# A change to a kernel

A Trainium2 kernel in raw Bass. Each change is traced through the code before it is run; then its result is given, and at the end why.

## The inputs

From the reference program:

~~~python
D_MODEL = 1024
BATCH = 1
SEQ = 128
DEPTH = 2
DEC_BATCH = 1
DEC_SEQ = 256
PAST_LEN = 128
GRID_W = 64
HEAD_DIM = 64
N_Q_HEADS = 8
N_KV_HEADS = 2
GROUP = N_Q_HEADS // N_KV_HEADS
ATT_W = N_Q_HEADS * HEAD_DIM
KV_W = N_KV_HEADS * HEAD_DIM
N_FREQ = HEAD_DIM // 4
ROPE_THETA = 10000.0
CONV_W = 512
POOL_W = 512
POOL_SIZES = (2, 4, 8, 16)
POOL_GROUPS = 4
POOL_GC = POOL_W // POOL_GROUPS
N_BRANCH = 4
BRANCH_W = 512
D_FF = -(-(8 * D_MODEL) // (3 * 256)) * 256
BLOCK = 128
WINDOW = 128
EPS = 1e-6
NEG = -1e30
kernel_name = "hybrid_diffusion_prefix_trunk_step"
_drawn_inputs = setup_inputs
def setup_inputs(seed: int = 0) -> dict:
    key = jax.random.key(seed)
    ks = jax.random.split(key, 32)
    n = lambda k, s, sc: jax.random.normal(k, s, jnp.float32) * sc
    n_in = 2 * ATT_W + 4 * KV_W + 3 * CONV_W + POOL_W + N_BRANCH * D_MODEL
    cshape = (DEC_BATCH, DEPTH, PAST_LEN, N_KV_HEADS, HEAD_DIM)
    return {
        'x_prompt': n(ks[0], (BATCH, SEQ, D_MODEL), 1.0),
        'x_sample': n(ks[1], (DEC_BATCH, DEC_SEQ, D_MODEL), 1.0),
        'cache_k_attn': n(ks[2], cshape, 1.0),
        'cache_v_attn': n(ks[3], cshape, 1.0),
        'cache_k_win': n(ks[4], cshape, 1.0),
        'cache_v_win': n(ks[5], cshape, 1.0),
        'c': n(ks[6], (DEC_BATCH, D_MODEL), 1.0),
        'c_ctx': n(ks[7], (D_MODEL,), 1.0),
        'w_mod': n(ks[8], (DEPTH, D_MODEL, 6 * D_MODEL), 0.5 * D_MODEL ** -0.5),
        'b_mod': n(ks[9], (DEPTH, 6 * D_MODEL), 0.01),
        'g_mix': 1.0 + n(ks[10], (DEPTH, D_MODEL), 0.02),
        'g_ffn': 1.0 + n(ks[11], (DEPTH, D_MODEL), 0.02),
        'w_in': n(ks[12], (DEPTH, D_MODEL, n_in), D_MODEL ** -0.5),
        'gq_attn': 1.0 + n(ks[13], (DEPTH, HEAD_DIM), 0.02),
        'gk_attn': 1.0 + n(ks[14], (DEPTH, HEAD_DIM), 0.02),
        'gq_win': 1.0 + n(ks[15], (DEPTH, HEAD_DIM), 0.02),
        'gk_win': 1.0 + n(ks[16], (DEPTH, HEAD_DIM), 0.02),
        'sink_win': n(ks[17], (DEPTH, N_Q_HEADS), 0.5),
        'conv_w': n(ks[18], (DEPTH, 3, CONV_W), 3 ** -0.5),
        'pool_w': n(ks[19], (DEPTH, POOL_GROUPS, POOL_GC, POOL_GC), POOL_GC ** -0.5),
        'pool_scale': 1.0 + n(ks[20], (DEPTH, POOL_W), 0.1),
        'w_branch': n(ks[21], (DEPTH, N_BRANCH, BRANCH_W, D_MODEL), BRANCH_W ** -0.5),
        'w_out': n(ks[22], (DEPTH, D_MODEL, D_MODEL), D_MODEL ** -0.5),
        'w_gate_up': n(ks[23], (DEPTH, D_MODEL, 2 * D_FF), D_MODEL ** -0.5),
        'w_down': n(ks[24], (DEPTH, D_FF, D_MODEL), D_FF ** -0.5),
    }
def setup_inputs(seed=0):
    import zlib
    import numpy as np
    out = dict(_drawn_inputs(seed))
    spreads = {}
    factors = {'cache_k_attn': 6.536,
     'cache_v_attn': 5.238,
     'cache_k_win': 5.266,
     'cache_v_win': 4.307,
     'b_mod': 3.164,
     'g_mix': 2.835,
     'g_ffn': 7.342,
     'gq_attn': 8.0,
     'gk_attn': 2.848,
     'gq_win': 8.0,
     'gk_win': 2.725,
     'sink_win': 8.0,
     'pool_scale': 2.87}
    for name, (base, spread) in spreads.items():
        noise = np.random.default_rng([zlib.crc32(name.encode()), seed]).standard_normal(out[name].shape)
        drawn = base * np.exp(spread * noise) if base else spread * noise
        out[name] = __import__('jax').numpy.asarray(drawn.astype(out[name].dtype))
    for name, factor in factors.items():
        out[name] = (out[name] * factor).astype(out[name].dtype)
    return out
~~~

## The kernel

This version passes the check below. Parts that the changes do not touch are left out, as marked.

~~~python
from contextlib import ExitStack
import numpy as np
import concourse.bass as bass
import concourse.mybir as mybir
P = 128
F32 = mybir.dt.float32
F32R = mybir.dt.float32r
ALU = mybir.AluOpType
ACT = mybir.ActivationFunctionType
AXX = mybir.AxisListType.X
DEPTH = 2
D = 1024
DC = D // P
T_LAT, T_CTX = 256, 128
T = T_LAT + T_CTX
TT = T // P
# ... lines 17 to 28 left out
EPS = 1e-6
# ... lines 30 to 36 left out
LOOKAHEAD = 3
RING = 4
# ... lines 39 to 41 left out
V_BMOD, V_GMIX, V_GFFN, V_CONV, V_PSC, V_GAIN = 0, 48, 56, 64, 76, 80
NV = 84
NVX = NV + 4
M_SH1, M_SC1, M_G1, M_SH2, M_SC2, M_G2 = range(0, 48, 8)
K_ID, K_PERM, K_HEAD, K_MEAN = 0, 128, 256, 258
NK_FIRST = 260
K_MASK, K_COS, K_SIN, K_EDGE = 260, 516, 772, 1028
NK = 1028 + 128
# ... lines 50 to 83 left out
def plan():
    units, slab_of = [], []
    def add(kind, indices, K, slab):
# ... lines 87 to 130 left out
    for i, at in reversed(list(enumerate((6, 7, 7, 7, 8, 9, 10, 11, 12, 13)))):
# ... lines 132 to 166 left out
    for x, at in enumerate((2, 4, 6, 8, 10, 12)):
# ... lines 168 to 181 left out
        at = base["down"] + 1 + 2 * (x - 20)
# ... lines 183 to 196 left out
def packed(arrays):
    w = np.zeros((DEPTH, S, P, SLAB), np.float32)
    for l in range(DEPTH):
        for s, what in enumerate(SLABS):
# ... lines 201 to 203 left out
            elif kind == "pair":
                rows = arrays["w_in"][l].reshape(DC, P, -1).transpose(1, 0, 2)
# ... lines 206 to 208 left out
            elif kind == "heads":
                rows = arrays["w_branch"][l, what[1]].reshape(2, 4, 64, D).transpose(0, 2, 1, 3).reshape(P, 4, D)
# ... lines 211 to 219 left out
    mod = arrays["w_mod"].reshape(DEPTH, DC, P, 24, 256).transpose(0, 3, 2, 1, 4).reshape(DEPTH, 24, P, SLAB)
# ... lines 221 to 224 left out
assert U % RING == 0 and S % RING == 0
class Signal:
    def __init__(self, sem, per_layer, before=0, step=1):
        self.sem, self.per_layer, self.before, self.step = sem, per_layer, before, step
    def __call__(self, l, k):
        return self.sem, (l * self.per_layer + (k + self.before + 1)) * self.step
class Steps:
    def __init__(self, sem, sizes, name):
        self.sem, self.sizes, self.name = sem, sizes, name
# ... lines 234 to 246 left out
def program(nc, io, sizes):
    with ExitStack() as ctx:
        base = (nc.sbuf_base + 63) // 64 * 64
        top = base
        def place(name, shape, dt=F32, at=None):
            nonlocal top
            size = (2 if dt == mybir.dt.bfloat16 else 4) * int(np.prod(shape[1:]))
            size = (size + 31) // 32 * 32
            if at is None:
                at, top = top, top + size
            place.end = at + size
            return nc.alloc_sbuf_tensor_at(name, shape, dt, offset=at)
        raw = place("raw", [P, RING, SLAB])
        w_hi = place("w_hi", [P, RING, DC * P], F32R)
        w_lo = place("w_lo", [P, RING, DC * P], F32R)
# ... lines 262 to 266 left out
        G = top
# ... lines 268 to 273 left out
        Z = G + 2 * 16 * T * 4
        merged = place("merged", [P, DC, T], at=Z)
        gate_t = place("gate_t", [P, 4, T], at=Z + DC * T * 4)
# ... lines 277 to 286 left out
        pin = place("pin", [P, 2, PL], at=Z)
        ps_a = place("ps_a", [P, PL], at=place.end)
        ps_b = place("ps_b", [P, PL], at=place.end)
        cz = place("cz", [P, ZL], at=place.end)
        cy = place("cy", [P, 2, ZL - 1], at=place.end)
        cu = place("cu", [P, 2, T], at=place.end)
        cgb = place("cgb", [P, 2, T], at=place.end)
# ... lines 294 to 299 stand in the diff
        cond_sg = place("cond_sg", [2 * DC, 2, P], at=place.end)
        start_w = place("start_w", [P, 4, SLAB], at=place.end)
        assert place.end <= Z
        q_at = top
        q_hi = place("q_hi", [P, 8, T], F32R)
        q_lo = br_lo[:, 8:16, :]
        x_sq = place("x_sq", [P, 2, T], at=q_at)
        x_acc = place("x_acc", [P, T], at=place.end)
        k_hi = place("k_hi", [P, 2, PAST + T], F32R)
        vals = place("vals", [P, 2, 1 + TT, KVW])
# ... lines 310 to 320 left out
        cond_all = place("cond_all", [P, 2, D], at=q_at + 3 * T * 4)
        mod_t = place("mod_t", [P, 2, D], at=place.end)
        unread = place("unread", [P, D], mybir.dt.bfloat16, at=place.end)
# ... lines 324 to 330 left out
        const = place("const", [P, NK])
        cond = place("cond", [P, DC, 32])
        cond_t = place("cond_t", [P, 2, 2 * DC], at=A0 + 4096)
        vec_all = place("vec_all", [P, DEPTH, NVX])
        vec = place("vec", [P, NVX])
# ... lines 336 to 340 left out
        sink = place("sink", [P, DEPTH, NQ])
        nsink = place("nsink", [P, NQ])
        st = place("st", [P, 80])
        exponent = place("exponent", [P, 1])
        mod_sums = place("mod_sums", [P, 6, 2, 2])
        dot_sums = mod_sums[:, 0, :, :]
        q_rs = place("q_rs", [P, 10, 2 * TT])
        assert top <= nc.sbuf_usable_end, (top, nc.sbuf_usable_end)
        x_ms, x_rs = st[:, 0:3], st[:, 4:7]
# ... lines 350 to 355 stand in the diff
            return ctx.enter_context(nc.psum_tensor(name, shape, F32))
        bank = psum("bank", [P, RING, 512])
        sc = psum("sc", [P, 2, 512])
        tr = psum("tr", [P, 2, 512])
        def signal(name, per_layer, before=0, step=1):
            return Signal(ctx.enter_context(nc.semaphore(name)), per_layer, before, step)
        slab_in = [signal(f"slab_in{s}", S // RING, step=32) for s in range(RING)]
        start_in = [signal(f"start_in{s}", 0, step=32) for s in range(6)]
        mod_in = [signal(f"mod_in{s}", 0, step=32) for s in range(2)]
        late_in = [signal(f"late_in{s}", 1, step=32) for s in range(4)]
        dot_in = [signal(f"dot_in{s}", 0, step=16) for s in range(2)]
        cond_in = signal("cond_in", 0, step=16)
        cond_stored = signal("cond_stored", 0, step=16)
        tail_in = [signal(f"tail_in{s}", 0, step=32) for s in range(3)]
        unit_done = signal("unit_done", U, before=RING)
        x_stat = signal("x_stat", 2)
# ... lines 372 to 389 left out
        turned = signal("turned", 0)
# ... lines 391 to 411 left out
        x_squared = signal("x_squared", 16, before=8)
        ff_tanh = signal("ff_tanh", FC)
        ff_hi = signal("ff_hi", FC)
        cond_tanh = signal("cond_tanh", 0)
        lo_ready = signal("lo_ready", U, before=8)
        vec_ready = signal("vec_ready", 1)
        x_ms_ready = signal("x_ms_ready", 2)
# ... lines 419 to 449 left out
        x_ready = signal("x_ready", 16, before=8)
        ff_prod = signal("ff_prod", FC)
        ff_split = signal("ff_split", FC)
        evicted = signal("evicted", 0)
# ... lines 454 to 458 left out
        x_summed = signal("x_summed", 14, before=7)
        pads_zeroed = signal("pads_zeroed", 2)
        merge_done = signal("merge_done", 24)
        window_sums = signal("window_sums", 4)
        pool_step = ctx.enter_context(nc.semaphore("pool_step"))
# ... lines 464 to 470 stand in the diff
        kv_stored = signal("kv_stored", 1, step=16 * 4)
        y_stored = signal("y_stored", 0, step=16)
        block = ctx.enter_context(nc.Block())
        def load_vector(engine, k):
            rows = [
                (V_BMOD, 48, io["b_mod"]), (V_GMIX, 8, io["g_mix"]), (V_GFFN, 8, io["g_ffn"]),
                (V_CONV, 12, io["conv_w"]), (V_PSC, 4, io["pool_scale"]),
            ]
            if k < 5:
                r, n, src = rows[k]
                src = src.rearrange("l a (k p) -> (a k) l p", p=P) if k == 3 else src.rearrange("l (k p) -> k l p", p=P)
                engine.dma_start(vec_raw[r:r + n, :, :], src).then_inc(vectors_in.sem, 16)
            elif k < 9:
                g = k - 5
                src = io[("gq_attn", "gk_attn", "gq_win", "gk_win")[g]].unsqueeze(1).unsqueeze(0)
                engine.dma_start(vec_raw[V_GAIN + g:V_GAIN + g + 1, :, :].rearrange("a l (r c) -> a l r c", r=2),
                                 src.broadcast_to([1, DEPTH, 2, HD])).then_inc(vectors_in.sem, 16)
            else:
                src = io["sink_win"].rearrange("l h -> (l h)").unsqueeze(0)
                engine.dma_start(sink[:, :, :].rearrange("p l h -> p (l h)"), src.broadcast_to([P, DEPTH * NQ]))\
                    .then_inc(vectors_in.sem, 16)
        tail_bank = [sc[:, 0, :], sc[:, 1, :], tr[:, 1, :]]
        tail_slab = [tail_h0[:, :], tail_h1[:, :], tail_w[:, :]]
        tail_row = [next_row[:, 0, :], next_row[:, 1, :], mod_row[:, 0, :]]
        start_bank = [bank[:, 3, :], tr[:, 1, :], sc[:, 0, :], sc[:, 1, :]]
# ... lines 496 to 506 left out
        def attn_bank(i):
            n = len(attention_step(i)[1])
            return tr[:, 0, 512 - P * n:512].rearrange("p (c q) -> p c q", c=n)
# ... lines 510 to 513 left out
        late_bank = [sc[:, 0, :], sc[:, 1, :], tr[:, 1, :], bank[:, (N_F + 3) % RING, :]]
        late_w = [mod_w[:, 0, :], mod_w[:, 1, :], late_w0[:, :], late_w1[:, :]]
        late_row = [mod_row[:, 0, :], mod_row[:, 1, :], next_row[:, 0, :], next_row[:, 1, :]]
        cond_row = nc.dram_tensor("cond_row", (2, D), F32, kind="Internal").ap()
        def run_hooks(engine, l, n, it, hook, takes, mid):
# ... lines 519 to 523 left out
            if following:
                with engine.If(l < DEPTH - 1):
# ... lines 526 to 529 left out
        def load_mod(engine, w, l, at, done):
            rows = io["w_mod_pack"][l, at].rearrange("a p c -> p (a c)")
            for part in (slice(SLAB // 2, SLAB), slice(0, SLAB // 2)):
                engine.dma_start(w[:, part], rows[:, part]).then_inc(done, 16)
        def weights_of(n, to):
            u = UNITS[n]
            K, j, slot = u["K"], u["part"], u["slab"] % RING
            if u["shape"] == "pair":
                dst = to[:, n % RING, :].rearrange("p (k g c) -> p k g c", k=DC, g=2)
                return dst, raw[:, slot, :].rearrange("p (k g i c) -> p k g i c", k=DC, g=2, i=2)[:, :, :, j, :]
            dst = to[:, n % RING, 0:K * P].rearrange("p (k c) -> p k c", k=K)
            return dst, raw[:, slot, 0:K * 2 * P].rearrange("p (k c) -> p k c", k=K)[:, :, P * j:P * j + P]
        @block.sync
        def _(sp):
            def slab(l, s, it=0, per=0):
                slot = s % RING
                layer = l % DEPTH if s < 2 and not isinstance(l, int) else l
                before, wrap = (s - RING) % S, U if s < RING else 0
                sp.wait_ge(*lo_ready(l, LAST_UNIT[before] - wrap + it * (2 * per)))
                dst, done = raw[:, slot, :], slab_in[slot].sem
                half = slab_width(s) // 2
                at = bass.ds(s + it * per, 1) if per else slice(s, s + 1)
                rows = io["w_pack"][layer, at].rearrange("a p c -> p (a c)")
                for part in (slice(0, half), slice(half, 2 * half)):
                    sp.dma_start(dst[:, part], rows[:, part]).then_inc(done, 16)
# ... lines 555 to 565 stand in the diff
                g = start_group(k)
                load_mod(sp, start_slot(k), 0, slice(g, g + 1), start_in[k % 6].sem)
            sp.dma_start(const[:, NK_FIRST:], io["const"][:, NK_FIRST:]).then_inc(loaded_all.sem, 16)
            sp.wait_ge(*cond_row_ready(0, 0))
            sp.dma_start(cond_row.rearrange("c (k p) -> (c k) p", p=P), cond_sg[:, 1, :]).then_inc(cond_stored.sem, 16)
            a0, a1 = UNITS[N_AC]["slab"], UNITS[N_O]["slab"]
            f1, d0 = UNITS[N_F + 4]["slab"], UNITS[N_D]["slab"]
            assert (a1 - a0) == 16 and (d0 - f1) == 20
            stores = UNITS[N_P + 8]["slab"]
            with sp.Fori(0, DEPTH) as l:
                for s in range(2, a0):
                    if s == stores:
                        for m, name in enumerate(("attn", "win")):
# ... lines 579 to 582 left out
                            sp.dma_start(io["v_" + name][0, l].rearrange("t h c -> t (h c)"), vals[:, m, TT, :])\
                                .then_inc(kv_stored.sem, 16)
                    slab(l, s)
                with sp.Fori(0, 2) as it:
                    for s in range(a0, a0 + 8):
                        slab(l, s, it, 8)
                for s in range(a1, f1):
                    slab(l, s)
                with sp.Fori(0, 5) as it:
                    for s in range(f1, f1 + 4):
                        slab(l, s, it, 4)
                for s in range(d0, S):
                    slab(l, s)
                with sp.If(l < DEPTH - 1):
                    slab(l + 1, 0)
                    slab(l + 1, 1)
            for k in range(2 * TT):
                t, half = k // 2, slice(D // 2 * (k % 2), D // 2 * (k % 2) + D // 2)
                sp.wait_ge(*result_out[k % 2](0, t))
                to = io["y_sample"][0, P * t:P * t + P, half] if t < 2 else io["y_prompt"][0, :, half]
                sp.dma_start(to, tok[:, t, half]).then_inc(y_stored.sem, 16)
            sp.wait_ge(*kv_stored(DEPTH - 1, 0))
            sp.wait_ge(*y_stored(0, 2 * TT - 1))
        @block.tensor
        def _(pe):
            def parts(n, k):
                K = UNITS[n]["K"]
                a = slice(k * P, k * P + P)
                return w_hi[:, n % RING, a], w_lo[:, n % RING, a]
# ... lines 612 to 629 left out
            def out_bank(n):
                u = UNITS[n]
                b = (u["i"] % 4) if u["kind"] == "down" else n % RING
                return bank[:, b, 0:T]
# ... lines 634 to 654 left out
            def statistics(l, which):
                pe.wait_ge(*x_summed(l, 7 * which - 1))
                pe.wait_ge(*x_squared(l, 8 * which - 1))
                for t in range(TT):
                    part = slice(P * t, P * t + P)
                    pe.matmul(tr[:, 0, t:t + 1], x_acc[:, part], const[:, K_MEAN:K_MEAN + 1], start=True, stop=False)
                    ins = pe.matmul(tr[:, 0, t:t + 1], x_sq[:, 1, part], const[:, K_MEAN:K_MEAN + 1], start=False, stop=True)
                ins.then_inc(x_stat.sem, 1)
# ... lines 663 to 681 left out
            def hook(l, what, i, it):
                if what == "mod":
# ... lines 684 to 687 left out
                    mod_matmul(sc[:, slot, :], mod_w[:, slot, :], mod_sum.sem)
                elif what == "sel":
                    pe.wait_ge(*mod_row_ready(0, mod_index(i, it)))
                    mod_turn(sc[:, i % 2, :], mod_row[:, i % 2, :], mod_col.sem)
# ... lines 692 to 699 left out
                elif what == "rnorm":
                    pe.wait_ge(*q_rs_ready(l, i))
                    claim(0)
                    for t in range(TT):
                        for g in range(2):
                            c = 2 * t + g
                            ins = pe.matmul(tr[64 * g:64 * g + 64, 0, P * t:P * t + P],
# ... lines 707 to 709 left out
                elif what == "vt":
                    pe.wait_ge(*v_copied(l, i))
                    claim(0)
                    for t in range(TT):
                        ins = pe.transpose(tr[:, 0, P * t:P * t + P], v_t[:, i, P * t:P * t + P], ident)
                    ins.then_inc(v_turned.sem, 1)
                    reader[0] = v_ready(l, i)
                elif what == "kout":
                    pe.wait_ge(*k_ready(l, i))
                    claim(0)
                    pe.transpose(tr[:, 0, 0:P], q_mix[:, i, CTX], ident).then_inc(k_turned.sem, 1)
                    reader[0] = k_out_ready(l, i)
                elif what == "cache":
                    pe.wait_ge(*past_in(l, 0))
                    claim(0)
                    pe.transpose(tr[:, 0, 0:P], k_past[:, i, :], ident).then_inc(past_turned.sem, 1)
                    reader[0] = past_split(l, i)
                elif what == "scores":
# ... lines 728 to 734 left out
                    for n, c in enumerate(cs):
                        for r, (q_, k_) in enumerate(((q_lo, k_hi[:, m, :]), (q_hi, k_lo[m]), (q_hi, k_hi[:, m, :]))):
                            for g in range(2):
                                a = slice(64 * g, 64 * g + 64)
                                ins = pe.matmul(sc[:, g, nk * n:nk * n + nk], q_[a, 4 * m + c, P * t:P * t + P], k_[a, ks],
                                                start=r == 0, stop=r == 2)
                    ins.then_inc(scores.sem, 1)
                elif what == "probsT":
# ... lines 743 to 745 left out
                    for g in range(2):
                        for b in range(3 if attention_step(i)[2] < 2 else 2):
                            ins = pe.transpose(tr[:, g, P * b:P * b + P], prob[:, i % 2, g, P * b:P * b + P], ident)
                    ins.then_inc(probs_turned.sem, 1)
                    reader[0] = reader[1] = probs_t_ready(l, i)
                elif what == "attn":
# ... lines 752 to 758 left out
                    for n in range(len(cs)):
                        to = slice(512 - P * (len(cs) - n), 512 - P * (len(cs) - n) + P)
                        for b, v in enumerate(tiles):
                            for g in range(2):
                                ins = pe.matmul(tr[64 * g:64 * g + 64, 0, to], vals[:, m, v, 64 * g:64 * g + 64],
                                                prob_t[:, i % 2, g, b + n, :], start=b == 0, stop=v == tiles[-1])
                    ins.then_inc(attn_out.sem, 1)
                elif what == "pool":
# ... lines 767 to 769 left out
                    pe.wait_ge(*lo_ready(l, n + 4))
                    for to, at in ((LAT, 16), (CTX, 32 + T_LAT)):
                        ins = pe.matmul(bank[:, n % RING, to], pw[:, i, :], pin[:, i % 2, at:at + to.stop - to.start],
                                        start=True, stop=True)
                    ins.then_inc(pooled.sem, 1)
# ... lines 775 to 811 stand in the diff
                    three_units(0, N_Q, lambda k: h_ready(0, k), range(2 * j - 2, 2 * j))
            three_units(0, N_Q, lambda k: h_ready(0, k), range(6, 8))
            with pe.Fori(0, DEPTH) as l:
                reader.clear()
                reader[1] = tail_ready(l, -1)
# ... lines 817 to 836 left out
                def late(x):
                    pe.wait_ge(*late_in[x](l, 0))
                    if x == 3:
                        pe.wait_ge(*x_ready(l, 7))
# ... lines 841 to 843 left out
                statistics(l, 1)
# ... lines 845 to 863 left out
                with pe.If(l < DEPTH - 1):
# ... lines 865 to 869 left out
                    statistics(l + 1, 0)
# ... lines 871 to 876 left out
            pe.wait_ge(*x_ready(DEPTH - 1, 15))
            for k in range(2 * TT):
                if k >= RING:
                    pe.wait_ge(*result_out[k % 2](0, (k - RING) // 2))
                for c in range(4):
                    ins = pe.transpose(bank[:, k % RING, P * c:P * c + P],
                                       x[:, 4 * (k % 2) + c, P * (k // 2):P * (k // 2) + P], ident)
                ins.then_inc(turned.sem, 1)
        @block.scalar
        def _(act):
            def split(l, n, it=0, per=0):
                u = UNITS[n]
                s = u["slab"]
                act.wait_ge(*slab_in[s % RING](l, s // RING + it * (per // 2 // RING)))
                act.wait_ge(*unit_done(l, n - RING + it * per))
                to, src = weights_of(n, w_hi)
                act.copy(to, src).then_inc(hi_ready.sem, 1)
            def post(l, n, it=0, per=0):
# ... lines 895 to 911 left out
                if kind == "norm":
# ... lines 913 to 917 left out
                    act.copy(q_raw[:, i % 3, :], ps).then_inc(q_copied.sem, 1)
                elif kind == "v":
                    act.copy(v_t[:, i, :], ps).then_inc(v_copied.sem, 1)
                elif kind == "u":
                    act.copy(cu[:, i % 2, :], ps).then_inc(conv_in.sem, 1)
                elif kind == "gb":
                    act.copy(cgb[:, i % 2, :], ps).then_inc(conv_in.sem, 1)
                elif kind == "pv":
# ... lines 926 to 930 left out
                    act.copy(pin[:, i % 2, 32 + T_LAT:32 + T], ps[:, CTX]).then_inc(pool_in.sem, 1)
                elif kind == "gate":
# ... lines 933 to 938 left out
                    act.activation(gate_t[:, i % 4, :], ps, ACT.Tanh, scale=0.5).then_inc(gate_ready.sem, 1)
                elif kind == "a":
                    act.activation(ff_t[:, i % 2, :], ps, ACT.Tanh, scale=0.5).then_inc(ff_tanh.sem, 1)
# ... lines 942 to 944 left out
            def square(l, k):
                act.wait_ge(*x_ready(l, k))
                if k % 8 == 1:
                    act.wait_ge(*x_stat(l, k // 8))
                else:
                    act.wait_ge(*x_summed(l, (k - 2) // 8 * 7 + (k - 2) % 8))
                act.activation(x_sq[:, k % 2, :], x[:, k % 8, :], ACT.Square).then_inc(x_squared.sem, 1)
            def hook(l, what, i, it):
# ... lines 953 to 962 left out
                elif what == "mod":
# ... lines 964 to 967 left out
                    act.copy(mod_row[:, i % 2, :], sc[:, i % 2, 0:2 * P]).then_inc(mod_row_ready.sem, 1)
                elif what == "cond_next":
                    act.wait_ge(*late_ready(l, 3))
                    act.dma_start(cond_all[:, :, :].rearrange("p c k -> p (c k)"),
                                  cond_row.rearrange("c k -> (c k)").unsqueeze(0).broadcast_to([P, 2 * D])).then_inc(cond_in.sem, 16)
# ... lines 973 to 978 left out
                elif what == "load_tail_next":
                    act.wait_ge(*(ff_split(l, FC - 1) if i == 2 else unit_done(l, N_D - 1)))
                    load_mod(act, tail_slab[i], (l + 1) % DEPTH, slice(DOTS // 2 + i, DOTS // 2 + i + 1),
# ... lines 982 to 985 left out
                elif what == "kout":
                    act.wait_ge(*k_turned(l, i))
                    act.copy(k_out[:, i, :], tr[:, 0, 0:P]).then_inc(k_out_ready.sem, 1)
                elif what == "cache":
                    act.wait_ge(*past_turned(l, i))
                    act.copy(k_hi[:, i, 0:PAST], tr[:, 0, 0:P]).then_inc(past_hi.sem, 1)
                elif what == "split":
                    act.wait_ge(*(k_ready(l, i) if i < 2 else q_mixed(l, i)))
                    to, src = qk_of(i)
                    act.copy(to[0], src).then_inc(qk_hi.sem, 1)
                elif what == "scores":
# ... lines 997 to 1001 left out
                    for n, c in enumerate(cs):
                        for g in range(2):
                            k, r = len(cs) * g + n, 2 * t + g
                            ins = act.activation(prob[:, i % 2, g, nk * n:nk * n + nk], sc[:, g, nk * n:nk * n + nk], ACT.Exp,
                                                 scale=q_rs[:, 2 + 4 * m + c, r:r + 1], bias=s_nm[i % 2][:, k:k + 1],
                                                 accum_out=s_sum[i % 2][:, k:k + 1])
# ... lines 1008 to 1010 left out
                elif what == "probsT":
# ... lines 1012 to 1017 left out
                    act.copy(prob_t[:, i % 2, :, 0:nb, :], tr[:, :, 0:P * nb].rearrange("p g (b q) -> p g b q", b=nb))\
                        .then_inc(probs_t_ready.sem, 1)
                elif what == "attn":
                    act.wait_ge(*attn_out(l, i))
                    act.copy(attended(br_hi, i), attn_bank(i)).then_inc(attn_hi.sem, 1)
                elif what == "conv":
                    act.wait_ge(*conv_ready(l, i))
                    act.copy(br_hi[:, i, LAT], cy[:, i % 2, 0:T_LAT])
                    act.copy(br_hi[:, i, CTX], cy[:, i % 2, T_LAT + 1:T + 1]).then_inc(conv_hi.sem, 1)
                elif what == "poolsplit":
                    act.wait_ge(*pooled(l, i))
                    n = BASE["pv"] + 8 * (i // 2) + i % 2
                    act.activation(br_hi[:, 4 + i, :], bank[:, (n + 1) % RING, 0:T], ACT.Identity,
                                   scale=vec[:, V_PSC + i:V_PSC + i + 1]).then_inc(pool_hi.sem, 1)
            def norm(l, which, start=None):
                shift = (M_SH1, M_SH2)[which]
                for d in range(DC):
# ... lines 1035 to 1041 left out
                    for c, part in enumerate((LAT, CTX)):
                        ins = act.activation(h_hi[:, d, part], nx[:, d % 4, part], ACT.Identity,
                                             scale=gain[:, which, d, c:c + 1], bias=modc[:, shift + d, c:c + 1])
                    ins.then_inc(h_hi_ready.sem, 1)
                    if which == 0 and d == 4:
                        split(l, LOOKAHEAD)
            def slot(l, n, it=0, per=0):
                if n + LOOKAHEAD >= U:
                    with act.If(l < DEPTH - 1):
                        split(l + 1, n + LOOKAHEAD - U)
                elif n:
                    split(l, n + LOOKAHEAD, it, per)
                run_hooks(act, l, n, it, hook, ("load", "mod", "cond_next", "load_next", "load_tail_next"), MID[n])
# ... lines 1055 to 1080 stand in the diff
                for n in range(0, N_AC):
                    slot(l, n)
                for it in range(2):
                    for n in range(N_AC, N_AC + 16):
                        slot(l, n, it, 16)
# ... lines 1086 to 1089 left out
                for j in range(4):
                    act.wait_ge(*late_sum(l, j))
                    act.copy(late_row[j], late_bank[j][:, 0:2 * P]).then_inc(late_row_ready.sem, 1)
# ... lines 1093 to 1100 left out
                with act.If(l < DEPTH - 1):
                    for j in range(3):
                        act.wait_ge(*tail_sum(0, j))
                        act.copy(tail_row[j], tail_bank[j][:, 0:2 * P]).then_inc(tail_row_ready.sem, 1)
                    norm(l + 1, 0)
            for k in range(1, 2 * TT, 2):
                act.wait_ge(*turned(0, 1 + DC + 2 * DEPTH + k))
                act.copy(tok[:, k // 2, D // 2:], bank[:, k % RING, :]).then_inc(result_out[1].sem, 1)
        @block.vector
        def _(dve):
            chain = Steps(dve_step, sizes, "dve")
            def split(l, n, it=0, per=0):
                dve.wait_ge(*hi_ready(l, n + it * per))
                to, src = weights_of(n, w_lo)
                hi, _ = weights_of(n, w_hi)
                dve.tensor_tensor(to, src, hi.bitcast(F32), ALU.subtract).then_inc(lo_ready.sem, 1)
            def lo_part(to, x_, hi, scale=None):
                if scale is None:
                    return dve.tensor_tensor(to, x_, hi.bitcast(F32), ALU.subtract)
                return dve.scalar_tensor_tensor(to, x_, scale, hi.bitcast(F32), ALU.mult, ALU.subtract)
            def residual(l, n, k):
                u = UNITS[n]
                b = (u["i"] % 4) if u["kind"] == "down" else n % RING
                g = (M_G1 if k < 8 else M_G2) + k % 8
                for c, part in enumerate((LAT, CTX)):
                    xs = x[:, k % 8, part]
                    ins = dve.scalar_tensor_tensor(xs, bank[:, b, part], modc[:, g, c:c + 1], xs, ALU.mult, ALU.add)
                ins.then_inc(x_ready.sem, 1)
            def before_split(l, n, it, per):
                u = UNITS[n]
                kind, i = u["kind"], u["i"]
                ps = bank[:, n % RING, 0:T]
# ... lines 1133 to 1149 left out
                elif kind == "proj":
# ... lines 1151 to 1154 left out
                    if b == 0:
                        dve.scalar_tensor_tensor(merged[:, d, :], t, 1.0, ps, ALU.add, ALU.mult).then_inc(merge_begun.sem, 1)
                    else:
                        dve.scalar_tensor_tensor(t, t, 1.0, ps, ALU.add, ALU.mult).then_inc(merge_product.sem, 1)
# ... lines 1159 to 1197 left out
            def hook(l, what, i, it):
# ... lines 1199 to 1203 left out
                elif what == "dot_next":
# ... lines 1205 to 1211 left out
                    for c, (sem, value) in enumerate((dot_first(0, j), dot_both(0, j))):
                        dve.scalar_tensor_tensor(unread[:, :], mod_t[:, i % 2, :], 1.0, cond_all[:, c, :], ALU.mult, ALU.mult,
                                                 accum_out=dot_sums[:, i % 2, c:c + 1]).then_inc(sem, 1)
# ... lines 1215 to 1225 left out
                elif what == "stat":
# ... lines 1227 to 1233 left out
                    if i < 2:
                        dve.tensor_scalar(q_ms[i % 2], ms, EPS, None, ALU.add).then_inc(q_ms_ready.sem, 1)
                    else:
                        dve.tensor_scalar(q_ms[i % 2], ms, EPS, SCALE ** -2, ALU.add, ALU.mult).then_inc(q_ms_ready.sem, 1)
# ... lines 1238 to 1248 left out
                    dve.tensor_tensor(mix[:, LAT], mix[:, LAT], q_rot[:, :], ALU.add).then_inc(q_mixed.sem, 1)
                elif what == "rnorm":
# ... lines 1251 to 1253 left out
                    dve.tensor_tensor(mix, mix, tr[:, 0, 0:T], ALU.mult).then_inc(k_ready.sem, 1)
                elif what == "cache":
                    dve.wait_ge(*past_hi(l, i))
                    lo_part(k_lo[i][:, 0:PAST], tr[:, 0, 0:P], k_hi[:, i, 0:PAST]).then_inc(past_split.sem, 1)
# ... lines 1258 to 1322 left out
                elif what == "poolsplit":
                    n = BASE["pv"] + 8 * (i // 2) + i % 2
                    dve.wait_ge(*pool_hi(l, i))
                    lo_part(br_lo[:, 4 + i, :], bank[:, (n + 1) % RING, 0:T], br_hi[:, 4 + i, :],
                            vec[:, V_PSC + i:V_PSC + i + 1]).then_inc(pool_split.sem, 1)
            def mean_square(l, which):
                dve.wait_ge(*x_stat(l, which))
                dve.tensor_scalar(x_ms, tr[:, 0, 0:TT], EPS, None, ALU.add).then_inc(x_ms_ready.sem, 1)
            def norm(l, which, start=None):
                sc_, g_ = (M_SC1, M_SC2)[which], (V_GMIX, V_GFFN)[which]
                shift, full = (M_SH1, M_SH2)[which], {}
                def gains(d, n, columns_in, k):
                    dve.wait_ge(*columns_in)
                    dve.scalar_tensor_tensor(gain[:, which, d:d + n, :], modc[:, sc_ + d:sc_ + d + n, :], 1.0,
                                             vec[:, g_ + d:g_ + d + n].unsqueeze(2).broadcast_to([P, n, 2]),
                                             ALU.add, ALU.mult).then_inc(gain_ready.sem, 1)
                    dve.wait_ge(*gain_ready(l, k))
                def normed(d):
                    if d >= 4:
                        dve.wait_ge(*h_hi_ready(l, 8 * which + d - 4))
                    dve.tensor_tensor(nx[:, d % 4, :], x[:, d, :], tr[:, 0, 0:T], ALU.mult).then_inc(x_normed.sem, 1)
                def whole(d):
                    dve.wait_ge(*x_normed(l, 8 * which + d))
                    for c, part in enumerate((LAT, CTX)):
                        ins = dve.tensor_scalar(nf[:, d % 4, part], nx[:, d % 4, part], gain[:, which, d, c:c + 1],
                                                modc[:, shift + d, c:c + 1], ALU.mult, ALU.add)
# ... lines 1349 to 1371 left out
            def slot(l, n, it=0, per=0):
# ... lines 1373 to 1375 left out
                if n + LOOKAHEAD >= U:
                    with dve.If(l < DEPTH - 1):
                        split(l + 1, n + LOOKAHEAD - U)
                elif n:
                    split(l, n + LOOKAHEAD, it, per)
                run_hooks(dve, l, n, it, hook, ("sel", "dot_next"), MID[n])
                if not first:
                    before_split(l, n, it, per)
                after_split(l, n, it, per)
            made, ff_made = {}, {}
            dve.nop().then_inc(lo_ready.sem, 8)
# ... lines 1387 to 1395 stand in the diff
            dve.wait_ge(*s)
            for c in range(2):
                dve.tensor_scalar(cond[:, :, c], cond_t[:, 0, DC * c:DC * c + DC], 0.5, None, ALU.mult)\
                    .then_inc(cond_ready.sem, 1)
# ... lines 1400 to 1412 stand in the diff
                dve.wait_ge(*vec_ready(l, 0))
                s = chain.made(dve.tensor_scalar(nsink[:, :], sink[:, bass.ds(at, 1), :].rearrange("p a v -> p (a v)"),
                                                 -1.0, None, ALU.mult))
                dve.wait_ge(*s)
            def start(j):
                for k in (2 * j, 2 * j + 1):
                    g = start_group(k)
# ... lines 1420 to 1430 stand in the diff
            with dve.Fori(0, DEPTH) as l:
                chain.enter("layer", l)
                for n in range(0, N_AC):
                    slot(l, n)
                for it in range(2):
# ... lines 1436 to 1441 left out
                mean_square(l, 1)
# ... lines 1443 to 1456 left out
                with dve.If(l < DEPTH - 1):
                    mean_square(l + 1, 0)
                    vectors(l + 1, (l + 1) % DEPTH)
                    norm(l + 1, 0)
                    split(l + 1, LOOKAHEAD)
# ... lines 1462 to 1465 left out
                chain.leave(DEPTH)
            for k in range(0, 2 * TT, 2):
                dve.wait_ge(*turned(0, 1 + DC + 2 * DEPTH + k))
                dve.tensor_copy(tok[:, k // 2, 0:D // 2], bank[:, k % RING, :]).then_inc(result_out[0].sem, 1)
        @block.gpsimd
        def _(pool):
            chain = Steps(pool_step, sizes, "pool")
            def add_square(l, k):
                if k % 8 in (0, 7):
                    return
                pool.wait_ge(*x_squared(l, k))
                if k % 8 == 1:
                    pool.tensor_tensor(x_acc[:, :], x_sq[:, 0, :], x_sq[:, 1, :], ALU.add).then_inc(x_summed.sem, 2)
                    return
                pool.wait_ge(*x_summed(l, k // 8 * 7 + k % 8 - 1))
                pool.tensor_tensor(x_acc[:, :], x_acc[:, :], x_sq[:, k % 2, :], ALU.add).then_inc(x_summed.sem, 1)
            def window(l, i):
# ... lines 1483 to 1486 left out
                s = chain.made(pool.tensor_tensor(ps_a[:, 1:PL], p[:, 0:PL - 1], p[:, 1:PL], ALU.add))
                src, dst, size, lo = ps_a, ps_b, 2, 1
                while size < w:
# ... lines 1490 to 1492 left out
                    s = chain.made(pool.tensor_tensor(dst[:, a:b], src[:, a - hf:b - hf], src[:, a + hf:b + hf], ALU.add))
                    src, dst, size, lo = dst, src, 2 * size, a
                pool.wait_ge(*s)
                edge = const[:, K_EDGE + 32 * i:K_EDGE + 32 * i + 32].rearrange("p (s e) -> p s e", e=8)
                for sq_, at, step in ((0, 16, T_LAT - 8), (1, 32 + T_LAT, T_CTX - 8)):
                    for e in range(2):
                        v = src[:, at + e * step:at + e * step + 8]
                        ins = pool.tensor_tensor(v, v, edge[:, 2 * sq_ + e, :], ALU.mult)
                ins.then_inc(window_sums.sem, 1)
            def merge(l, i, it):
# ... lines 1503 to 1505 left out
                if i >= 8:
                    pool.wait_ge(*merge_done(l, i - 8 + it * 8))
                m = merged[:, d, :]
                pool.tensor_tensor(m, m, gate_t[:, d % 4, :], ALU.add).then_inc(merge_done.sem, 1)
            def rms(l, which):
# ... lines 1511 to 1518 stand in the diff
                chain.enter("layer", l)
                pool.wait_ge(*gain_ready(l, 3))
                for m, name in enumerate(("attn", "win")):
                    pool.dma_start(k_past[:, m, :], io["cache_k_" + name][0, l].rearrange("t h c -> t (h c)"))\
                        .then_inc(past_in.sem, 16)
# ... lines 1524 to 1527 left out
                for i in range(10):
                    pool.wait_ge(*q_ms_ready(l, i))
                    pool.tensor_tensor(q_rs[:, i, :], q_ms[i % 2], exponent[:, 0:1].broadcast_to([P, 2 * TT]), ALU.pow)\
# ... lines 1531 to 1541 left out
                for k in range(8):
                    add_square(l, k)
                rms(l, 1)
                for k in range(8, 16):
                    add_square(l, k)
                with pool.If(l < DEPTH - 1):
                    rms(l + 1, 0)
                chain.leave(DEPTH)
SHAPES_OUT = {
    "y_prompt": (1, T_CTX, D), "y_sample": (1, T_LAT, D),
    "k_attn": (1, DEPTH, T_CTX, NKV, HD), "v_attn": (1, DEPTH, T_CTX, NKV, HD),
    "k_win": (1, DEPTH, T_CTX, NKV, HD), "v_win": (1, DEPTH, T_CTX, NKV, HD),
}
def build(make, shapes, sizes):
    nc = make()
    io = {n: nc.dram_tensor(f"in_{n}", s, F32, kind="ExternalInput").ap() for n, s in shapes.items()}
    io |= {n: nc.dram_tensor(f"out_{n}", s, F32, kind="ExternalOutput").ap() for n, s in SHAPES_OUT.items()}
    program(nc, io, sizes)
    return nc
def kernel(**inputs):
# ... lines 1562 to 1564 left out
    arrays["const"] = constants()
    arrays["w_pack"], arrays["w_mod_pack"] = packed(arrays)
    arrays["w_mod_t"] = np.ascontiguousarray(arrays["w_mod"].transpose(0, 2, 1)).reshape(DEPTH, 48, P, D)
# ... lines 1568 to 1575 left out
~~~

## The check

Each version is built for the chip and then run in the instruction-level simulator with its race detector on. The run must end, and the outputs must be finite and agree with the reference within bounds. A version can fail by a data race, a semaphore race, a deadlock, NaN or inf, wrong values, a read of memory that it has not written, or a refusal by the build. The simulator fills memory that was never written with NaN and refuses most reads of bytes that still belong to an earlier tile.

## Change 1, to the kernel above

~~~diff
--- before.py
+++ after.py
@@ -294,6 +294,7 @@
         assert place.end <= top, (place.end, top)
         nx = place("nx", [P, 4, T], at=Z)
         nf = place("nf", [P, 4, T], at=place.end)
+        start_sq = place("start_sq", [P, TT, D], at=Z)
         tok = place("tok", [P, TT, D], at=G)
         vec_raw = place("vec_raw", [NV, DEPTH, P], at=G + TT * D * 4)
         c_raw = place("c_raw", [2 * DC, P], at=place.end)
@@ -350,6 +351,7 @@
         q_ms = [st[:, 8 + 8 * i:14 + 8 * i] for i in range(2)]
         s_max, s_nm = st[:, 40:44], [st[:, 44 + 4 * i:48 + 4 * i] for i in range(2)]
         s_sum = [st[:, 52 + 4 * i:56 + 4 * i] for i in range(2)]
+        tok_sq = st[:, 72:72 + TT]
         s_sd, s_se, s_r = st[:, 60:64], st[:, 64:68], st[:, 68:72]
         ident = const[:, K_ID:K_ID + P]
         def psum(name, shape):
@@ -464,7 +466,7 @@
         loaded = signal("loaded", 0, step=16)
         loaded_all = signal("loaded_all", 0, step=16)
         vectors_in = signal("vectors_in", 0, step=16)
-        tok_in = signal("tok_in", 0, step=16)
+        tok_in = [signal(f"tok_in{t}", 0, step=16) for t in range(TT)]
         past_in = signal("past_in", 1, step=16 * 2)
         vals_in = signal("vals_in", 1, step=16 * 2)
         pw_in = signal("pw_in", 1, step=16)
@@ -555,11 +557,11 @@
             sp.dma_start(const[:, 0:NK_FIRST], io["const"][:, 0:NK_FIRST]).then_inc(loaded.sem, 16)
             sp.dma_start(c_raw[0:DC, :], io["c"].rearrange("a (k p) -> (a k) p", p=P)).then_inc(loaded.sem, 16)
             sp.dma_start(c_raw[DC:2 * DC, :], io["c_ctx"].rearrange("(k p) -> k p", p=P)).then_inc(loaded.sem, 16)
-            for k in range(10):
+            for k in range(4):
                 load_vector(sp, k)
+            slab(0, 0)
             for k in range(8):
                 if k == 2:
-                    slab(0, 0)
                     slab(0, 1)
                 if k >= 6:
                     sp.wait_ge(*start_sum(0, k - 6))
@@ -775,37 +777,39 @@
             def after(l, n, it=0):
                 run_hooks(pe, l, n, it, hook, ("mod", "sel"), [])
             pe.nop().then_inc(unit_done.sem, RING)
+            pe.nop().then_inc(x_stat.sem, 1)
             pe.wait_ge(*loaded(0, 2))
-            pe.wait_ge(*tok_in(0, TT - 1))
+            pe.transpose(tr[:, 1, 0:2 * DC], c_raw[:, :], const[0:2 * DC, K_ID:K_ID + 2 * DC]).then_inc(turned.sem, 1)
+            for t in range(TT):
+                pe.wait_ge(*tok_in[t](0, 0))
             for k in range(DC):
                 if k >= RING:
                     pe.wait_ge(*x_ready(0, k - RING - 8))
                 for t in range(TT):
                     ins = pe.transpose(bank[:, k % RING, P * t:P * t + P], tok[:, t, P * k:P * k + P], ident)
                 ins.then_inc(turned.sem, 1)
-            pe.transpose(tr[:, 1, 0:2 * DC], c_raw[:, :], const[0:2 * DC, K_ID:K_ID + 2 * DC]).then_inc(turned.sem, 1)
             pe.wait_ge(*vectors_in(0, 9))
             for l in range(DEPTH):
-                if l:
-                    pe.wait_ge(*evicted(0, 2 * l - 1))
-                pe.transpose(tr[:, 0, P * l:P * l + NV], vec_raw[:, l, :], const[0:NV, K_ID:K_ID + NV])\
-                    .then_inc(turned.sem, 1)
-                pe.wait_ge(*evicted(0, 2 * l))
-                pe.matmul(tr[:, 0, 256 + 4 * l:256 + 4 * l + 4], const[:, K_PERM:K_PERM + P],
-                          vec_all[:, l, V_GAIN:V_GAIN + 4], start=True, stop=True).then_inc(turned.sem, 1)
-            pe.wait_ge(*evicted(0, 2 * DEPTH - 1))
+                pe.transpose(sc[:, l, 0:NV], vec_raw[:, l, :], const[0:NV, K_ID:K_ID + NV]).then_inc(turned.sem, 1)
             pe.wait_ge(*cond_ready(0, 1))
+            pe.wait_ge(*x_ready(0, -1))
             for j in range(4):
                 for k in (2 * j, 2 * j + 1):
                     pe.wait_ge(*start_in[k % 6](0, k // 6))
                     if k >= 4:
                         pe.wait_ge(*start_ready(0, k - 4))
+                    if k == 2:
+                        pe.wait_ge(*evicted(0, 2 * DEPTH - 1))
                     mod_matmul(start_bank[k % 4], start_slot(k), start_sum.sem)
+                if j == 0:
+                    for l in range(DEPTH):
+                        pe.wait_ge(*evicted(0, l))
+                        pe.matmul(sc[:, l, 256:256 + 4], const[:, K_PERM:K_PERM + P],
+                                  vec_all[:, l, V_GAIN:V_GAIN + 4], start=True, stop=True).then_inc(turned.sem, 1)
                 for k in (2 * j, 2 * j + 1):
                     pe.wait_ge(*start_row_ready(0, k))
                     mod_turn(start_bank[k % 4], next_row[:, k % 2, :], start_col.sem)
                 if j == 0:
-                    statistics(0, 0)
                     broadcast(0, 0)
                     three_units(0, N_Q, lambda k: h_ready(0, k), range(2))
                 if j > 1:
@@ -1055,26 +1059,28 @@
                 post(l, n, it, per)
             for t in range(TT):
                 rows = io["x_sample"][0, P * t:P * t + P, :] if t < 2 else io["x_prompt"][0]
-                act.dma_start(tok[:, t, :], rows).then_inc(tok_in.sem, 16)
-            for k in range(DC):
-                if k == 4:
-                    act.wait_ge(*turned(0, DC))
-                    act.activation(cond_t[:, 0, :], tr[:, 1, 0:2 * DC], ACT.Tanh, scale=0.5).then_inc(cond_tanh.sem, 1)
-                    act.copy(cond_t[:, 1, :], tr[:, 1, 0:2 * DC]).then_inc(cond_tanh.sem, 1)
-                    act.activation(cond_sg[:, 0, :], c_raw[:, :], ACT.Tanh, scale=0.5).then_inc(cond_tanh.sem, 1)
-                act.wait_ge(*x_ready(0, k - 8))
-                if k >= 2:
-                    act.wait_ge(*x_summed(0, k - 2 - 7))
-                act.activation(x_sq[:, k % 2, :], x[:, k, :], ACT.Square).then_inc(x_squared.sem, 1)
+                act.dma_start(tok[:, t, :], rows).then_inc(tok_in[t].sem, 16)
+            for k in range(4, 10):
+                load_vector(act, k)
+            act.wait_ge(*turned(0, 0))
+            act.activation(cond_t[:, 0, :], tr[:, 1, 0:2 * DC], ACT.Tanh, scale=0.5).then_inc(cond_tanh.sem, 1)
+            act.copy(cond_t[:, 1, :], tr[:, 1, 0:2 * DC]).then_inc(cond_tanh.sem, 1)
+            act.activation(cond_sg[:, 0, :], c_raw[:, :], ACT.Tanh, scale=0.5).then_inc(cond_tanh.sem, 1)
+            for t in range(TT):
+                act.wait_ge(*tok_in[t](0, 0))
+                ins = act.activation(start_sq[:, t, :], tok[:, t, :], ACT.Square, scale=D ** -0.5,
+                                     accum_out=tok_sq[:, t:t + 1])
+            ins.then_inc(x_squared.sem, 8)
             def start(j):
                 for k in (2 * j, 2 * j + 1):
                     act.wait_ge(*start_sum(0, k))
                     if k >= 2:
                         act.wait_ge(*start_col(0, k - 2))
                     act.copy(next_row[:, k % 2, :], start_bank[k % 4][:, 0:2 * P]).then_inc(start_row_ready.sem, 1)
+            split(0, 0)
+            split(0, 1)
             start(0)
-            for n in range(LOOKAHEAD):
-                split(0, n)
+            split(0, 2)
             norm(0, 0, start)
             act.wait_ge(*cond_stored(0, 0))
             with act.Fori(0, DEPTH) as l:
@@ -1387,9 +1393,6 @@
             dve.nop().then_inc(dot_both.sem, 1)
             dve.nop().then_inc(dot_ready.sem, 1)
             dve.nop().then_inc(tail_ready.sem, 3)
-            for k in range(DC):
-                dve.wait_ge(*turned(0, k))
-                dve.tensor_copy(x[:, k, :], bank[:, k % RING, 0:T]).then_inc(x_ready.sem, 1)
             s = chain.made(dve.memset(cond[:, :, :], 0.0))
             dve.wait_ge(*cond_tanh(0, 1))
             s = chain.made(dve.scalar_tensor_tensor(cond_t[:, 0, :], cond_t[:, 0, :], 1.0, cond_t[:, 1, :], ALU.add, ALU.mult))
@@ -1400,13 +1403,12 @@
             dve.wait_ge(*cond_tanh(0, 2))
             dve.scalar_tensor_tensor(cond_sg[:, 1, :], cond_sg[:, 0, :], 1.0, c_raw[:, :], ALU.add, ALU.mult)\
                 .then_inc(cond_row_ready.sem, 1)
+            for k in range(DC):
+                dve.wait_ge(*turned(0, 1 + k))
+                dve.tensor_copy(x[:, k, :], bank[:, k % RING, 0:T]).then_inc(x_ready.sem, 1)
             for l in range(DEPTH):
-                dve.wait_ge(*turned(0, 1 + DC + 2 * l))
-                dve.tensor_copy(vec_all[:, l, 0:NV], tr[:, 0, P * l:P * l + NV]).then_inc(evicted.sem, 1)
-                dve.wait_ge(*turned(0, 2 + DC + 2 * l))
-                dve.tensor_copy(vec_all[:, l, NV:NVX], tr[:, 0, 256 + 4 * l:256 + 4 * l + 4]).then_inc(evicted.sem, 1)
-            dve.wait_ge(*evicted(0, 2 * DEPTH - 1))
-            dve.wait_ge(*vectors_in(0, 9))
+                dve.wait_ge(*turned(0, 1 + DC + l))
+                dve.tensor_copy(vec_all[:, l, 0:NV], sc[:, l, 0:NV]).then_inc(evicted.sem, 1)
             def vectors(l, at):
                 dve.tensor_copy(vec[:, :], vec_all[:, bass.ds(at, 1), :].rearrange("p a v -> p (a v)"))\
                     .then_inc(vec_ready.sem, 1)
@@ -1420,11 +1422,18 @@
                     dve.wait_ge(*start_col(0, k))
                     mod_columns(slice(2 * g, 2 * g + 2), start_bank[k % 4], 2 + k % 4, vec_all[:, 0, 2 * g:2 * g + 2],
                                 start_added(0, k), start_ready.sem)
+            dve.wait_ge(*x_squared(0, -1))
+            dve.tensor_scalar(x_ms, tok_sq, EPS, None, ALU.add).then_inc(x_ms_ready.sem, 1)
+            split(0, 0)
+            split(0, 1)
+            for l in range(DEPTH):
+                dve.wait_ge(*turned(0, 1 + DC + DEPTH + l))
+                dve.tensor_copy(vec_all[:, l, NV:NVX], sc[:, l, 256:256 + 4]).then_inc(evicted.sem, 1)
+            dve.wait_ge(*evicted(0, 2 * DEPTH - 1))
+            dve.wait_ge(*vectors_in(0, 9))
             vectors(0, 0)
             start(0)
-            mean_square(0, 0)
-            for n in range(LOOKAHEAD):
-                split(0, n)
+            split(0, 2)
             norm(0, 0, start)
             split(0, LOOKAHEAD)
             dve.wait_ge(*loaded_all(0, 0))
@@ -1511,8 +1520,7 @@
                 pool.wait_ge(*x_ms_ready(l, which))
                 pool.tensor_tensor(x_rs, x_ms, exponent[:, 0:1].broadcast_to([P, TT]), ALU.pow).then_inc(x_rs_ready.sem, 1)
             pool.wait_ge(*chain.made(pool.memset(exponent[:, :], -0.5)))
-            for k in range(DC):
-                add_square(0, k - 8)
+            pool.nop().then_inc(x_summed.sem, 7)
             rms(0, 0)
             pool.wait_ge(*loaded_all(0, 0))
             with pool.Fori(0, DEPTH) as l:
~~~

### Trace

1. Hunks in order.
 - `start_sq` [P, 3, 1024] is placed at Z.
 - `tok_sq = st[:, 72:75]` is added.
 - `tok_in` becomes three semaphores.
 - SP loads vectors 0-3 and slab 0 earlier.
 - PE gives `x_stat` 1 by a nop, turns `c_raw` first, turns the vectors into `sc[:, l]`, delays the gain matmuls to j = 0, and drops `statistics(0, 0)`.
 - ACT loads vectors 4-9, squares `tok` with `accum_out`, adds 8 to `x_squared`, and splits units 0 and 1 before `start(0)`.
 - DVE moves the x copies, evicts the vectors in two passes, forms `x_ms` from `tok_sq`, and splits earlier.
 - Pool replaces eight `add_square` calls by a nop adding 7.

2. Space. `start_sq` takes 3·1024·4 = 12288 bytes from Z. `nx` is 4·384·4 = 6144 bytes at Z and `nf` the next 6144, so the three end together. The following placement, `tok`, has `at=G`, so the changed `place.end` feeds nothing. `merged` covers the same 12288 bytes but belongs to the layer. The start block ends below Z by its assert: 12288 + 1024 + 512 + 1024 plus `start_w`. `st` is 80 wide and the last named slice before is `s_r` at 68:72, so 72:75 is free among the printed names.

3. Could `nx` be written while ACT still writes `start_sq`? `ins.then_inc(x_squared.sem, 8)` sits on the third activation, and ACT is strict FIFO. DVE runs `dve.wait_ge(*x_squared(0, -1))`, value -1 + 8 + 1 = 8, before `norm(0, 0, start)`. The overlap is ordered. The places of start slots 4 and 5 are in left-out lines. The old code already writes `nx` and `nf` during the start phase, which makes an overlap there unlikely but does not print it.

4. Values of the new statistic. Each activation gives the row sum of (x·D^-0.5)², the mean square of a token. Partition p of tile t is token 128t + p, and the old `tr[:, 0, t:t+1]` had output partition = token too. `x_ms = tok_sq + EPS` has the shape [P, 3] that `rms` expects. `accum_out` into a column per activation, back to back with one increment on the last, is the form used in "scores". ACT and DVE operands are fp32 in SBUF, which is legal.

5. `turned`, count by hand. `c_raw` gives 1; x transposes give 2..9; vector transposes 10, 11; gain matmuls 12, 13. Waits: ACT `turned(0, 0)` = 1; DVE `turned(0, 1 + k)` = 2..9; `turned(0, 1 + DC + l)` = 10, 11; `turned(0, 1 + DC + DEPTH + l)` = 12, 13. The tail uses `1 + DC + 2 * DEPTH + k`, first value 14. All agree, with PE the only incrementer.

6. `evicted`: DVE gives 1, 2 for columns 0:NV, then 3, 4 for NV:NVX. The gain matmul l waits l + 1, so it reads written gains. Is `sc` reused too early? Start matmul k = 2 goes to `start_bank[2]` = `sc[:, 0]` and k = 3 to `sc[:, 1]`; before k = 2 PE waits for `evicted(0, 3)` = 4, when all four reads are done. While DVE reads `sc[:, 0]`, PE writes `sc[:, 1]`, a different bank; the matmul into `sc[:, 0]` waits for the first read. The Trainium skill's page on PSUM says the collision is by bank and quadrant, so these do not meet.

7. `bank[:, 3]` is `start_bank[0]`. The x copies k = 3 and 7 read it. PE has `pe.wait_ge(*x_ready(0, -1))` = 8, so all eight copies have completed. `tr[:, 1]` is `start_bank[1]`; ACT reads it twice for `cond_t`. PE waits `cond_ready(0, 1)`, and DVE produces that after `cond_tanh(0, 1)` = 2, the second ACT read. Both banks are covered. `tr[:, 0]` now has no user before `broadcast`, so the removed eviction waits guard nothing there.

8. Loads. `tok_in[t](0, 0)` = 16 each, waited by PE and ACT separately. `vectors_in` collects ten DMAs from two queues, but every wait asks for 160, the full total, which the skill's DMA page says means all data landed. PE waits for it before reading `vec_raw`; DVE waits before `vectors(0, 0)` reads `sink`. `c_raw` reaches ACT through `turned` after `loaded(0, 2)` = 48, and DVE through `cond_tanh`.

9. Replaced counts. Old `add_square` for k = 1..6 gave 2 + 5 = 7; the nop gives 7. `x_squared` gets 8 as before. `x_stat` gets 1, so `statistics(0, 1)` makes 2, which `mean_square(0, 1)` awaits. `x_ms_ready` gets 1 from the new DVE line, and `rms(0, 0)` awaits 1. In layer 0, `square(0, 1)` passes `x_stat(0, 0)` at once, but no start read of `x_sq` or `x_acc` remains to protect.

10. Can the new order lock? PE stalls at x transpose k = 4 for DVE's first copy. DVE is behind `cond_tanh`, which ACT gives after `turned` = 1, already done. ACT then needs `tok_in` and slab 0; SP issues slab 0 after waiting only for `lo_ready`, covered by the nop of 8. ACT `split(0, 0)` and `split(0, 1)` want `unit_done` 1 and 2 and have 4.

11. DVE next needs `x_squared` = 8 and `hi_ready` of units 0 and 1, all before ACT's `start(0)`. Then it waits for turned 12 and 13. PE reaches those after start matmuls 0 and 1 and `evicted` 1 and 2, none needing ACT's `start(0)`. ACT's `start(0)` needs only `start_sum`. Afterwards `split(0, 2)` stands in the same order on ACT and DVE, and slab 1 does not wait for either. SP's k = 6 waits for `start_sum(0, 0)`, from data already loaded. No cycle appears.

12. Pool's `rms` needs `x_ms_ready`, now given before DVE's splits, so `broadcast` is fed. Its body is left out; the removed `statistics` wrote only `tr[:, 0]` and `x_stat`, both accounted for.

13. Weighing: no fault found. The riskiest access is `start_sq` over `nx` and `nf`, closed by `dve.wait_ge(*x_squared(0, -1))`; next is the reuse of `sc`, closed by the wait for `evicted` 4 at k = 2. What remains is the left-out slot placement. The forecast is that the version passes.

Verdict before the run: it passes the check (chance of passing: 88 in 100).

### Result

The version passed the check. It also gave the right result on a Trainium2 chip.

## Why change 1 passed

A near version failed with a semaphore race:

~~~text
SemaphoreRace: Activation (I-6162) waits for semaphore $221 tok_in >= 16, which can be met by Activation (I-6148) (incremented it to 16) and also by Activation (I-6150) (incremented it to 48): on hardware the wait may pass after either.
~~~

From that version to this one:

~~~diff
--- before.py
+++ after.py
@@ -467,5 +467,5 @@
         loaded_all = signal("loaded_all", 0, step=16)
         vectors_in = signal("vectors_in", 0, step=16)
-        tok_in = signal("tok_in", 0, step=16)
+        tok_in = [signal(f"tok_in{t}", 0, step=16) for t in range(TT)]
         past_in = signal("past_in", 1, step=16 * 2)
         vals_in = signal("vals_in", 1, step=16 * 2)
@@ -781,5 +781,6 @@
             pe.wait_ge(*loaded(0, 2))
             pe.transpose(tr[:, 1, 0:2 * DC], c_raw[:, :], const[0:2 * DC, K_ID:K_ID + 2 * DC]).then_inc(turned.sem, 1)
-            pe.wait_ge(*tok_in(0, TT - 1))
+            for t in range(TT):
+                pe.wait_ge(*tok_in[t](0, 0))
             for k in range(DC):
                 if k >= RING:
@@ -1059,5 +1060,5 @@
             for t in range(TT):
                 rows = io["x_sample"][0, P * t:P * t + P, :] if t < 2 else io["x_prompt"][0]
-                act.dma_start(tok[:, t, :], rows).then_inc(tok_in.sem, 16)
+                act.dma_start(tok[:, t, :], rows).then_inc(tok_in[t].sem, 16)
             for k in range(4, 10):
                 load_vector(act, k)
@@ -1067,5 +1068,5 @@
             act.activation(cond_sg[:, 0, :], c_raw[:, :], ACT.Tanh, scale=0.5).then_inc(cond_tanh.sem, 1)
             for t in range(TT):
-                act.wait_ge(*tok_in(0, t))
+                act.wait_ge(*tok_in[t](0, 0))
                 ins = act.activation(start_sq[:, t, :], tok[:, t, :], ACT.Square, scale=D ** -0.5,
                                      accum_out=tok_sq[:, t:t + 1])
~~~

The easiest place to break is the new per-tile read on ACT. Before the change only PE waited on `tok_in`, for `tok_in(0, TT - 1)`, that is 48, the total of three DMAs, which no partial set can reach. Now ACT squares each tile as it arrives, so it needs to know which DMA has landed.

The line that keeps this right is `tok_in = [signal(f"tok_in{t}", 0, step=16) for t in range(TT)]`, with `.then_inc(tok_in[t].sem, 16)` on each load and `act.wait_ge(*tok_in[t](0, 0))` before each `activation`.

The near version kept one semaphore and waited `tok_in(0, t)`: 16, 32, 48. The message names I-6162 waiting for 16, met by I-6148 (to 16) or by I-6150 (to 48). The wait is likely the one for tile 0, and the two increments likely those of the first and third load.

The deciding rule stands in the message and in the Trainium skill's DMA page: completion is not FIFO per issuing engine, and two DMAs in flight on one semaphore can fill each other's count, so each in-flight slot that is waited for by itself needs its own. With three semaphores, 16 can come from one DMA only. The near version on a chip: not run.

The trace in hindsight. The forecast was right. Step 8 decided it by noting `tok_in[t](0, 0)` as 16 each, but it gave no reason why separate semaphores were needed, applied the full-total argument only to `vectors_in`, and step 13 left `tok_in` out of its riskiest places. Steps 3, 10 and 12 rested partly on left-out lines: the start slots, `LAST_UNIT` behind the `lo_ready` waits, and the body of `broadcast`. The pass settles those doubts for the simulator, and the chip run gave the right result.

To carry over. When a change turns one wait for the total of several DMAs into waits for each of them, check that each DMA in flight has its own semaphore, because a partial count does not say which transfer landed.
